# Rescheduling the shared expert's last down projection on the tensor engine, around the start of the routed-expert steps

A Trainium2 kernel in raw Bass, reviewed for correctness before it was run.

## The reference

~~~python
import math
import jax, jax.numpy as jnp
from jax import lax
import numpy as np
D_MODEL = 1024
BATCH = 1
SEQ = 128
DEPTH = 2
DEC_BATCH = 1
DEC_SEQ = 256
PAST_LEN = 128
GRID_W = 64
D_CONV = D_MODEL // 4
D_HYENA = D_MODEL // 4
D_ATTN = D_MODEL - D_CONV - D_HYENA
DIFF_DK = 64
N_HEADS = D_ATTN // (2 * DIFF_DK)
DIFF_DV = 2 * DIFF_DK
IN_COLS = 2 * D_CONV + 3 * D_HYENA + 3 * D_ATTN
CONV_WIDTH = 31
SHORT_WIDTH = 3
HYENA_ORDER = 2
HYENA_EMB = 17
HYENA_BANDS = (HYENA_EMB - 1) // 2
HYENA_HIDDEN = 64
HYENA_MIN_DECAY = math.log(1e-2) / 1.5
HYENA_MAX_DECAY = math.log(1e-2) / 0.3
N_EXPERTS = 64
TOP_K = 8
N_GROUPS = 8
TOPK_GROUPS = 4
GROUP_SCORE_TOP = 2
D_EXPERT = 256
D_SHARED = 256
ROUTED_SCALE = 2.5
EXPERT_BLOCK = 128
Q_BLOCK = 128
ROPE_BASE = 10000.0
EPS = 1e-6
N_MOD = 6
kernel_name = 'diff_hymba_flow_step'
def rms_norm(x, g):
    x32 = x.astype(jnp.float32)
    y = x32 * lax.rsqrt(jnp.mean(x32 * x32, axis=-1, keepdims=True) + EPS)
    return y.astype(x.dtype) * g
def layer_norm(x, g, b):
    x32 = x.astype(jnp.float32)
    mu = jnp.mean(x32, axis=-1, keepdims=True)
    var = jnp.mean(jnp.square(x32 - mu), axis=-1, keepdims=True)
    return ((x32 - mu) * lax.rsqrt(var + EPS)).astype(x.dtype) * g + b
def dwconv(x, w, b):
    pad = (w.shape[0] - 1) // 2
    y = lax.conv_general_dilated(x, w[:, None, :], window_strides=(1,), padding=[(pad, pad)],
                                 dimension_numbers=('NWC', 'WIO', 'NWC'),
                                 feature_group_count=x.shape[-1])
    return y + b
def conformer_group(u, p):
    a = u[..., :D_CONV] * jax.nn.sigmoid(u[..., D_CONV:])
    a = dwconv(a, p['conv_w'], p['conv_b'])
    a = layer_norm(a, p['conv_ln_g'], p['conv_ln_b'])
    return jax.nn.silu(a)
def hyena_filter_spectrum(L, p):
    f32 = jnp.float32
    t = jnp.linspace(0.0, 1.0, L, dtype=f32)
    bands = jnp.linspace(1e-4, HYENA_BANDS - 1, HYENA_BANDS, dtype=f32)
    ang = (2.0 * math.pi / L) * jnp.arange(L, dtype=f32)[:, None] * bands[None, :]
    feats = jnp.concatenate([t[:, None], jnp.cos(ang), -jnp.sin(ang)], axis=-1)
    fr = p['hy_freq'].astype(f32)
    hid = jnp.sin(fr * (feats @ p['hy_w1'].astype(f32) + p['hy_b1'].astype(f32)))
    hid = jnp.sin(fr * (hid @ p['hy_w2'].astype(f32) + p['hy_b2'].astype(f32)))
    filt = (hid @ p['hy_w3'].astype(f32)).reshape(L, 2, HYENA_ORDER, D_HYENA)
    deltas = jnp.abs(jnp.linspace(HYENA_MIN_DECAY, HYENA_MAX_DECAY, D_HYENA, dtype=f32))
    window = jnp.exp(-t[:, None] * deltas[None, :])
    filt = filt * window[:, None, None, :]
    fwd, bwd = filt[:, 0], filt[:, 1]
    k = jnp.concatenate([fwd, jnp.zeros((1, HYENA_ORDER, D_HYENA), f32), bwd[:0:-1]], axis=0)
    return jnp.fft.rfft(k, axis=0)
def hyena_group(u, p):
    L = u.shape[1]
    u = dwconv(u, p['hy_short_w'], p['hy_short_b'])
    v, x1, x2 = jnp.split(u, 3, axis=-1)
    kf = hyena_filter_spectrum(L, p)
    z = v.astype(jnp.float32)
    for o, gate in enumerate((x1, x2)):
        spec = jnp.fft.rfft(z, n=2 * L, axis=1)
        conv = jnp.fft.irfft(spec * kf[None, :, o, :], n=2 * L, axis=1)[:, :L]
        z = gate.astype(jnp.float32) * (conv + p['hy_bias'][o].astype(jnp.float32) * z)
    return z.astype(u.dtype)
def axial_angles(L):
    rows = L // GRID_W
    row = jnp.repeat(jnp.arange(rows), GRID_W).astype(jnp.float32)
    col = jnp.tile(jnp.arange(GRID_W), rows).astype(jnp.float32)
    n = DIFF_DK // 4
    inv = ROPE_BASE ** (-jnp.arange(n, dtype=jnp.float32) / n)
    return row[:, None] * inv[None, :], col[:, None] * inv[None, :]
def rope_half(x, ang):
    x1, x2 = jnp.split(x, 2, axis=-1)
    cos, sin = jnp.cos(ang), jnp.sin(ang)
    return jnp.concatenate([x1 * cos - x2 * sin, x1 * sin + x2 * cos], axis=-1)
def apply_axial_rope(x, ang):
    ang_r, ang_c = ang
    x32 = x.astype(jnp.float32)
    half = DIFF_DK // 2
    out = jnp.concatenate([rope_half(x32[..., :half], ang_r[:, None, :]),
                           rope_half(x32[..., half:], ang_c[:, None, :])], axis=-1)
    return out.astype(x.dtype)
def diff_attention(q, k, v, lam):
    B, H, Lq = q.shape[:3]
    nb = Lq // Q_BLOCK
    scale = DIFF_DK ** -0.5
    k32 = k.astype(jnp.float32)
    v32 = v.astype(jnp.float32)
    qb = jnp.moveaxis(q.astype(jnp.float32).reshape(B, H, nb, Q_BLOCK, 2, DIFF_DK), 2, 0)
    def block(qi):
        s = jnp.einsum('bhqcd,bhkcd->cbhqk', qi, k32) * scale
        pr = jax.nn.softmax(s, axis=-1)
        return jnp.einsum('bhqk,bhkd->bhqd', pr[0] - lam * pr[1], v32)
    o = lax.map(block, qb)
    return jnp.moveaxis(o, 0, 2).reshape(B, H, Lq, DIFF_DV)
def mixer(h, p, l, ctx_kv, ang):
    B, L, _ = h.shape
    u = h @ p['w_in']
    u_a = u[..., :2 * D_CONV]
    u_b = u[..., 2 * D_CONV:2 * D_CONV + 3 * D_HYENA]
    u_c = u[..., 2 * D_CONV + 3 * D_HYENA:]
    y_a = conformer_group(u_a, p)
    y_b = hyena_group(u_b, p)
    q, k, v = jnp.split(u_c, 3, axis=-1)
    q = q.reshape(B, L, N_HEADS, 2, DIFF_DK).transpose(0, 2, 1, 3, 4)
    k = k.reshape(B, L, N_HEADS, 2, DIFF_DK).transpose(0, 2, 1, 3, 4)
    v = v.reshape(B, L, N_HEADS, DIFF_DV).transpose(0, 2, 1, 3)
    if ang is not None:
        q = apply_axial_rope(q, ang)
        k = apply_axial_rope(k, ang)
    if ctx_kv is None:
        k_all, v_all = k, v
    else:
        k_all = jnp.concatenate([ctx_kv[0].astype(k.dtype), k], axis=2)
        v_all = jnp.concatenate([ctx_kv[1].astype(v.dtype), v], axis=2)
    lam_init = 0.8 - 0.6 * math.exp(-0.3 * l)
    f32 = jnp.float32
    lam = (jnp.exp(jnp.sum(p['lam_q1'].astype(f32) * p['lam_k1'].astype(f32)))
           - jnp.exp(jnp.sum(p['lam_q2'].astype(f32) * p['lam_k2'].astype(f32))) + lam_init)
    o = diff_attention(q, k_all, v_all, lam).astype(h.dtype)
    o = rms_norm(o, p['subln_g']) * (1.0 - lam_init)
    o = o.transpose(0, 2, 1, 3).reshape(B, L, D_ATTN)
    y = jnp.concatenate([y_a, y_b, o], axis=-1) @ p['w_out']
    return y, k, v
def swiglu(x, wg, wu, wd):
    return (jax.nn.silu(x @ wg) * (x @ wu)) @ wd
def moe(h, p):
    T, D = h.shape
    f32 = jnp.float32
    s = jax.nn.sigmoid(h.astype(f32) @ p['router_w'].astype(f32))
    sel = s + p['router_b'].astype(f32)
    per_group = N_EXPERTS // N_GROUPS
    gscore = lax.top_k(sel.reshape(T, N_GROUPS, per_group), GROUP_SCORE_TOP)[0].sum(-1)
    _, gidx = lax.top_k(gscore, TOPK_GROUPS)
    gmask = jnp.any(gidx[:, :, None] == jnp.arange(N_GROUPS)[None, None, :], axis=1)
    masked = jnp.where(jnp.repeat(gmask, per_group, axis=1), sel, -jnp.inf)
    _, eidx = lax.top_k(masked, TOP_K)
    w = jnp.take_along_axis(s, eidx, axis=1)
    w = w / jnp.sum(w, axis=-1, keepdims=True) * ROUTED_SCALE
    N = T * TOP_K
    flat_e = eidx.reshape(N)
    flat_tok = jnp.repeat(jnp.arange(T), TOP_K)
    flat_w = w.reshape(N)
    order = jnp.argsort(flat_e)
    se, stok, sw = flat_e[order], flat_tok[order], flat_w[order]
    counts = jnp.bincount(flat_e, length=N_EXPERTS)
    starts = jnp.cumsum(counts) - counts
    pcounts = ((counts + EXPERT_BLOCK - 1) // EXPERT_BLOCK) * EXPERT_BLOCK
    pend = jnp.cumsum(pcounts)
    pstart = pend - pcounts
    dest = pstart[se] + (jnp.arange(N) - starts[se])
    n_blocks = -(-N // EXPERT_BLOCK) + N_EXPERTS
    P = n_blocks * EXPERT_BLOCK
    x_buf = jnp.zeros((P, D), h.dtype).at[dest].set(h[stok])
    w_buf = jnp.zeros((P,), f32).at[dest].set(sw)
    tok_buf = jnp.full((P,), T, jnp.int32).at[dest].set(stok.astype(jnp.int32))
    block_e = jnp.minimum(jnp.searchsorted(pend, jnp.arange(n_blocks) * EXPERT_BLOCK, side='right'),
                          N_EXPERTS - 1)
    wg, wu, wd = p['exp_w_gate'], p['exp_w_up'], p['exp_w_down']
    def expert_block(args):
        xb, e = args
        return swiglu(xb, wg[e], wu[e], wd[e])
    y_buf = lax.map(expert_block, (x_buf.reshape(n_blocks, EXPERT_BLOCK, D), block_e)).reshape(P, D)
    routed = jax.ops.segment_sum(y_buf.astype(f32) * w_buf[:, None], tok_buf, num_segments=T + 1)[:T]
    shared = swiglu(h, p['sh_w_gate'], p['sh_w_up'], p['sh_w_down'])
    return (shared.astype(f32) + routed).astype(h.dtype)
def trunk_layer(x, cond, p, l, ctx_kv, ang):
    mod = cond @ p['w_mod'] + p['b_mod']
    sh1, sc1, g1, sh2, sc2, g2 = jnp.split(mod[:, None, :], N_MOD, axis=-1)
    h = rms_norm(x, p['g_pre_mix']) * (1.0 + sc1) + sh1
    y, k, v = mixer(h, p, l, ctx_kv, ang)
    x = x + g1 * rms_norm(y, p['g_post_mix'])
    h = rms_norm(x, p['g_pre_ffn']) * (1.0 + sc2) + sh2
    B, L, D = x.shape
    y = moe(h.reshape(B * L, D), p).reshape(B, L, D)
    x = x + g2 * rms_norm(y, p['g_post_ffn'])
    return x, k, v
def setup_inputs(seed: int = 0) -> dict:
    key = jax.random.key(seed)
    ks = iter(jax.random.split(key, 48))
    def nrm(shape, scale=1.0):
        return jax.random.normal(next(ks), shape, jnp.float32) * scale
    def gain(shape):
        return 1.0 + nrm(shape, 0.05)
    D = D_MODEL
    return {
        'x_prompt': nrm((BATCH, SEQ, D)),
        'x_sample': nrm((DEC_BATCH, DEC_SEQ, D)),
        'cache_k': nrm((DEC_BATCH, DEPTH, N_HEADS, PAST_LEN, 2 * DIFF_DK)),
        'cache_v': nrm((DEC_BATCH, DEPTH, N_HEADS, PAST_LEN, DIFF_DV)),
        'c': nrm((DEC_BATCH, D)),
        'c_ctx': nrm((D,)),
        'w_mod': nrm((DEPTH, D, N_MOD * D), 0.5 * D ** -0.5),
        'b_mod': nrm((DEPTH, N_MOD * D), 0.02),
        'g_pre_mix': gain((DEPTH, D)),
        'g_post_mix': gain((DEPTH, D)),
        'g_pre_ffn': gain((DEPTH, D)),
        'g_post_ffn': gain((DEPTH, D)),
        'w_in': nrm((DEPTH, D, IN_COLS), D ** -0.5),
        'w_out': nrm((DEPTH, D_CONV + D_HYENA + D_ATTN, D), D ** -0.5),
        'conv_w': nrm((DEPTH, CONV_WIDTH, D_CONV), CONV_WIDTH ** -0.5),
        'conv_b': nrm((DEPTH, D_CONV), 0.02),
        'conv_ln_g': gain((DEPTH, D_CONV)),
        'conv_ln_b': nrm((DEPTH, D_CONV), 0.02),
        'hy_short_w': nrm((DEPTH, SHORT_WIDTH, 3 * D_HYENA), SHORT_WIDTH ** -0.5),
        'hy_short_b': nrm((DEPTH, 3 * D_HYENA), 0.02),
        'hy_w1': nrm((DEPTH, HYENA_EMB, HYENA_HIDDEN), HYENA_EMB ** -0.5),
        'hy_b1': nrm((DEPTH, HYENA_HIDDEN), 0.02),
        'hy_w2': nrm((DEPTH, HYENA_HIDDEN, HYENA_HIDDEN), HYENA_HIDDEN ** -0.5),
        'hy_b2': nrm((DEPTH, HYENA_HIDDEN), 0.02),
        'hy_freq': gain((DEPTH, HYENA_HIDDEN)),
        'hy_w3': nrm((DEPTH, HYENA_HIDDEN, 2 * HYENA_ORDER * D_HYENA), 0.05 * HYENA_HIDDEN ** -0.5),
        'hy_bias': nrm((DEPTH, HYENA_ORDER, D_HYENA), 1.0),
        'lam_q1': nrm((DEPTH, DIFF_DK), 0.1),
        'lam_k1': nrm((DEPTH, DIFF_DK), 0.1),
        'lam_q2': nrm((DEPTH, DIFF_DK), 0.1),
        'lam_k2': nrm((DEPTH, DIFF_DK), 0.1),
        'subln_g': gain((DEPTH, DIFF_DV)),
        'router_w': nrm((DEPTH, D, N_EXPERTS), D ** -0.5),
        'router_b': nrm((DEPTH, N_EXPERTS), 0.01),
        'exp_w_gate': nrm((DEPTH, N_EXPERTS, D, D_EXPERT), D ** -0.5),
        'exp_w_up': nrm((DEPTH, N_EXPERTS, D, D_EXPERT), D ** -0.5),
        'exp_w_down': nrm((DEPTH, N_EXPERTS, D_EXPERT, D), D_EXPERT ** -0.5),
        'sh_w_gate': nrm((DEPTH, D, D_SHARED), D ** -0.5),
        'sh_w_up': nrm((DEPTH, D, D_SHARED), D ** -0.5),
        'sh_w_down': nrm((DEPTH, D_SHARED, D), D_SHARED ** -0.5),
    }
def reference(x_prompt, x_sample, cache_k, cache_v, c, c_ctx, w_mod, b_mod, g_pre_mix, g_post_mix,
              g_pre_ffn, g_post_ffn, w_in, w_out, conv_w, conv_b, conv_ln_g, conv_ln_b, hy_short_w,
              hy_short_b, hy_w1, hy_b1, hy_w2, hy_b2, hy_freq, hy_w3, hy_bias, lam_q1, lam_k1, lam_q2,
              lam_k2, subln_g, router_w, router_b, exp_w_gate, exp_w_up, exp_w_down, sh_w_gate,
              sh_w_up, sh_w_down):
    def params(l):
        return {
            'w_mod': w_mod[l], 'b_mod': b_mod[l],
            'g_pre_mix': g_pre_mix[l], 'g_post_mix': g_post_mix[l],
            'g_pre_ffn': g_pre_ffn[l], 'g_post_ffn': g_post_ffn[l],
            'w_in': w_in[l], 'w_out': w_out[l],
            'conv_w': conv_w[l], 'conv_b': conv_b[l], 'conv_ln_g': conv_ln_g[l], 'conv_ln_b': conv_ln_b[l],
            'hy_short_w': hy_short_w[l], 'hy_short_b': hy_short_b[l],
            'hy_w1': hy_w1[l], 'hy_b1': hy_b1[l], 'hy_w2': hy_w2[l], 'hy_b2': hy_b2[l],
            'hy_freq': hy_freq[l], 'hy_w3': hy_w3[l], 'hy_bias': hy_bias[l],
            'lam_q1': lam_q1[l], 'lam_k1': lam_k1[l], 'lam_q2': lam_q2[l], 'lam_k2': lam_k2[l],
            'subln_g': subln_g[l],
            'router_w': router_w[l], 'router_b': router_b[l],
            'exp_w_gate': exp_w_gate[l], 'exp_w_up': exp_w_up[l], 'exp_w_down': exp_w_down[l],
            'sh_w_gate': sh_w_gate[l], 'sh_w_up': sh_w_up[l], 'sh_w_down': sh_w_down[l],
        }
    cond_ctx = jax.nn.silu(c_ctx)[None, :]
    x = x_prompt
    ctx_k, ctx_v = [], []
    for l in range(DEPTH):
        x, k, v = trunk_layer(x, cond_ctx, params(l), l, None, None)
        b, nh, L = k.shape[:3]
        ctx_k.append(k.reshape(b, nh, L, 2 * DIFF_DK))
        ctx_v.append(v)
    y_prompt = x
    new_cache_k = jnp.stack(ctx_k, axis=1)
    new_cache_v = jnp.stack(ctx_v, axis=1)
    cond_lat = jax.nn.silu(c)
    ang = axial_angles(x_sample.shape[1])
    x = x_sample
    for l in range(DEPTH):
        ck = cache_k[:, l]
        ck = ck.reshape(ck.shape[0], N_HEADS, ck.shape[2], 2, DIFF_DK)
        x, _, _ = trunk_layer(x, cond_lat, params(l), l, (ck, cache_v[:, l]), ang)
    y_sample = x
    return (y_prompt, y_sample, new_cache_k, new_cache_v)
_drawn_inputs = setup_inputs
def setup_inputs(seed=0):
    import zlib
    import numpy as np
    out = dict(_drawn_inputs(seed))
    spreads = {}
    factors = {}
    for name, (base, spread) in spreads.items():
        noise = np.random.default_rng([zlib.crc32(name.encode()), seed]).standard_normal(out[name].shape)
        drawn = base * np.exp(spread * noise) if base else spread * noise
        out[name] = __import__('jax').numpy.asarray(drawn.astype(out[name].dtype))
    for name, factor in factors.items():
        out[name] = (out[name] * factor).astype(out[name].dtype)
    return out
~~~

## The kernel before

This version passed the check below.

Parts that the change does not touch are left out, as marked.

~~~python
import math
from contextlib import ExitStack
import concourse.bass as bass
from concourse import mybir
F32 = mybir.dt.float32
F32R = mybir.dt.float32r
ALU = mybir.AluOpType
ACT = mybir.ActivationFunctionType
AX = mybir.AxisListType.X
P = 128
DM = 1024
KD = DM // P
DEPTH = 2
NT = 3
TOK = NT * P
SEG = ((0, 128, 0), (128, 256, 1))
NH = 4
DK = 64
CW = 31
CPAD = CW // 2
CBW = CPAD + 128 + CPAD + 256 + CPAD
RWW = 1 + 128 + 1 + 256 + 1
CAW = CBW - CW + 1
NE = 64
DE = 256
EPS = 1e-6
NMOD = 12
MT = 32
SLOTS = 3
CHW = 4096
EXW = 3 * KD * DE
NBUF = 4
NPAIR, NFULL = 30, 4
NU = NPAIR + NFULL
LSTN, SORTN = 4, 10
BIG = 1.0e30
REPL = -3.0e38
NONE = 1024.0
MAGIC = 12582912.0
SEC = ("sh1", "sc1", "g1", "sh2", "sc2", "g2")
UTILES = ("a0", "g0", "a1", "g1", "v0", "v1", "x10", "x11", "x20", "x21")
CONST = {}
# ... lines 43 to 48 left out
NCONST = _n
FIRST = CONST["cond"][1]
PAR = {}
# ... lines 52 to 57 left out
NPAR = _n
# ... lines 59 to 70 left out
def build(nc, I, O):
    lam_init = [0.8 - 0.6 * math.exp(-0.3 * l) for l in range(DEPTH)]
    with ExitStack() as ctx:
        def sb(name, shape, dt=F32, c=ctx):
            return c.enter_context(nc.sbuf_tensor(name, shape, dt))
        X = sb("X", [P, NT, DM])
        with ExitStack() as ht:
            HT = sb("HT", [P, KD, TOK], c=ht)
        YH = sb("YH", [P, DM], F32R)
        YL = sb("YL", [P, DM], F32R)
        SCAT = sb("SCAT", [P, 2, TOK], F32R)
        sb("unused", [P, KD * TOK - 2 * DM - 2 * TOK])
        RING = sb("RING", [P, SLOTS * CHW])
        GROW = sb("GROW", [P, 2, DM])
        CST = sb("CST", [P, NCONST])
        PR = sb("PR", [P, NPAR])
        COND = sb("COND", [P, KD, MT + 6])
        FOLD = sb("FOLD", [P, 8])
        MODC = sb("MODC", [P, 6, KD, 2])
        MODR = sb("MODR", [P, 6, KD, 2])
        ASC = sb("ASC", [P, 2, KD, 2])
        GC = sb("GC", [P, 2, KD, 2])
        ST = sb("ST", [P, 64])
        HALF = sb("HALF", [P, 6])
        SCR = sb("SCR", [P, 1088])
        RSM = sb("RSM", [P, 176])
        NRD = sb("NRD", [P, DEPTH], mybir.dt.int32)
        h_rows = nc.dram_tensor("h_rows", [TOK, DM], F32, kind="Internal").ap()
        PASSED = sb("PASSED", [1, 8])
        with ExitStack() as mx:
            QKV = sb("QKV", [P, NT, 3 * 512], c=mx)
            YT = sb("YT", [P, 8, TOK], c=mx)
            RW = sb("RW", [P, 6, RWW], c=mx)
            CO = sb("CO", [P, 6, TOK], c=mx)
            CB = sb("CB", [P, 2, CBW], c=mx)
            CA = sb("CA", [P, 2, CAW], c=mx)
            SG = sb("SG", [P, 2, TOK], c=mx)
            KSYS = sb("KSYS", [P, NT * 1536], c=mx)
            QT = sb("QT", [P, NH, TOK], c=mx)
            KT = sb("KT", [P, NH, 512], c=mx)
            VC = sb("VC", [P, NH, P], c=mx)
        with ExitStack() as me:
            with ExitStack() as hs:
                HTOK = sb("HTOK", [P, NT, DM], c=hs)
# ... lines 115 to 117 left out
            ACTV = sb("ACTV", [P, DE], c=me)[:, :]
            SGM = sb("SGM", [P, DE], c=me)[:, :]
            XG = sb("XG", [P, 2, DM], c=me)
            EX2 = sb("EX2", [P, 2, KD, P], c=me)
            AT = sb("AT", [P, 2, P], c=me)
            ONEHOT = sb("ONEHOT", [P, 2, NT, P], F32R, c=me)
            WB = sb("WB", [P, 2 * EXW], c=me)
            SW = sb("SW", [P, NT, 2 * NE], c=me)
            STK = sb("STK", [P, NT, P], c=me)
            PERM = sb("PERM", [P, 2 * NE], c=me)
            POSS = sb("POSS", [P, NT, NE], c=me)
            POSF = sb("POSF", [P, NT, NE], c=me)
            WFLAT = sb("WFLAT", [P, NT, NE], c=me)
            WS = sb("WS", [P, NT, NU, 6], F32R, c=me)
            LSTW = sb("LSTW", [P, NU], c=me)
            LSTT = sb("LSTT", [P, NU], c=me)
            IDX = sb("IDX", [P, NU], mybir.dt.int32, c=me)
            ORD = sb("ORD", [P, NE], mybir.dt.int32, c=me)
            RKM = sb("RKM", [P, 2 * NE], c=me)
            CAPR = sb("CAPR", [P, NE], c=me)
            PMOD = sb("PMOD", [P, 1], c=me)
            LF = sb("LF", [P, 2], c=me)
            IDXF = sb("IDXF", [P, 1], mybir.dt.int32, c=me)
            RHF = sb("RHF", [P, NT, 2], c=me)
            PCOL = sb("PCOL", [P, NT], c=me)
        RS3 = SCR[:, 0:192].rearrange("p (t e) -> p t e", t=NT)
        SEL = SCR[:, 192:384].rearrange("p (t e) -> p t e", t=NT)
# ... lines 145 to 147 left out
        MSK = SCR[:, 384:576].rearrange("p (t e) -> p t e", t=NT)
        SELM = SCR[:, 768:960].rearrange("p (t e) -> p t e", t=NT)
        KEYR = SCR[:, 960:1024]
        CMPR = SCR[:, 1024:1088]
        GSC = RSM[:, 0:24].rearrange("p (t g) -> p t g", t=NT)
        RNK = RSM[:, 24:48].rearrange("p (t g) -> p t g", t=NT)
        PEN = RSM[:, 48:72].rearrange("p (t g) -> p t g", t=NT)
        TOP = RSM[:, 72:96].rearrange("p (t g) -> p t g", t=NT)
        SUM, RCP = RSM[:, 96:99], RSM[:, 99:102]
        KEYC, RANK = RSM[:, 102:103], RSM[:, 103:104]
        OVER = RSM[:, 104:168]
        YHb, YLb = (YH, YH1), (YL, YL1)
        PSB = ctx.enter_context(nc.psum_tensor("PSB", [P, 8 * 512], F32))
        PS = [PSB[:, i * 512:(i + 1) * 512] for i in range(8)]
# ... lines 162 to 168 left out
        CN = CB[:, :, :].rearrange("p a b -> p (a b)")[:, 0:2 * TOK].rearrange("p (c n) -> p c n", c=2)
        KS = KSYS[:, 0:NT * 1024].rearrange("p (q a o n) -> p q a o n", q=NT, a=2, o=2)
        YS = KSYS[:, NT * 1024:NT * 1536].rearrange("p (q a n) -> p q a n", q=NT, a=2)
        FLT = QKV[:, :, :].rearrange("p a b -> p (a b)")
        FA = FLT[:, 0:1536].rearrange("p (t n) -> p t n", t=NT)
        FB = FLT[:, 1536:3072].rearrange("p (t n) -> p t n", t=NT)
        FW, BW = FLT[:, 3072:3584], FLT[:, 3584:4096]
        HID = CO[0:64, :, :]
        FRS = ST[0:64, 40:43]
        w3a = PAR["w3"][0]
        FEATS, W1 = PR[64:81, w3a:w3a + TOK], PR[64:81, w3a + TOK:w3a + TOK + 64]
        HTF = HT[:, :, :].rearrange("p k t -> p (k t)")
        EX = HTF[:, 0:1536].rearrange("p (b c n) -> p b c n", b=2, c=2)
        MROWS = (GROW[:, 0, :],) + (CO[:, :, :].rearrange("p a b -> p (a b)")[:, 0:DM],) * 3
        SQ = QT[:, :, :].rearrange("p a b -> p (a b)")
        PD = HTF[:, 1536:2304].rearrange("p (b n) -> p b n", b=2)
        PT = HTF[:, 2304:3072].rearrange("p (b n) -> p b n", b=2)
        RWF = RW[:, :, :].rearrange("p a b -> p (a b)")
        ZT = RWF[:, 0:768].rearrange("p (t n) -> p t n", t=NT)
        M1 = RWF[:, 768:1280].rearrange("p (a n) -> p a n", a=2)
        M2 = RWF[:, 1280:1792].rearrange("p (a n) -> p a n", a=2)
        ON = RWF[:, 1792:2048].rearrange("p (b n) -> p b n", b=2)
        RP = YT[:, 4:8, :].rearrange("p a b -> p (a b)")
        XN = (YT[:, :, :].rearrange("p a b -> p (a b)").rearrange("p (t d) -> p t d", t=NT),
              FLT[:, 0:NT * DM].rearrange("p (t d) -> p t d", t=NT))
        XNK = [x.rearrange("p t (q k) -> p t k q", k=KD) for x in XN]
        FTB = ((0, 2, 4), (4, 4, 4))
        YB = ((6, 0, 2), (0, 2, 4))
# ... lines 197 to 206 left out
        WIDE = (30, 31) + tuple(range(0, 6)) + (32,) + tuple(range(11, 18)) + (33,) + tuple(range(6, 11)) + tuple(range(18, 30))
# ... lines 208 to 211 left out
        OWNER = {0: -1}
# ... lines 213 to 218 left out
        def sem(name):
            if name not in sems:
                sems[name] = ctx.enter_context(nc.semaphore(name))
# ... lines 222 to 261 left out
        K_FILT, K_AU, K_DU, K_CV, K_SC, K_ROPE, K_LN, K_ZS, K_GATE, K_P = (
            12, 23, 4, 64, 36, 24, 15, 24, 8, 48)
        ORDER = (4, 5, 6, 7, 8, 9, 0, 1, 2, 3) + tuple(range(10, 19))
        PLACE = {n: i for i, n in enumerate(ORDER)}
        SLOT_USE = (
# ... lines 267 to 272 left out
        BEHIND = {3: 1, 7: 4, 8: 5, 9: 6, 10: 7, 11: 8, 12: 10, 13: 11, 14: 12, 15: 13, 19: 16, 20: 17, 21: 18, 22: 19, 23: 20}
        SLOT_OF = {key: (a, i + 1) for a, use in enumerate(SLOT_USE) for i, key in enumerate(use)}
        SECS = ((0, 2), (2, 6), (6, 8), (8, 12))
        GROUP = {s_: g_ for g_, (a_, b_) in enumerate(SECS) for s_ in range(a_, b_)}
# ... lines 277 to 284 left out
        AUC = {}
# ... lines 286 to 292 left out
        NUN = len(units)
# ... lines 294 to 508 left out
        def _(pe):
# ... lines 510 to 612 left out
                    mm = nc.tensor.matmul(PS[2][:, 0:TOK], cst("mean"), CN[:, c, :], start=(c == 0), stop=(c == 1))
                mm.then_inc(pe_ln, 1)
            def conv_var(l):
                pe.wait_ge(d_ln, K_LN * l + 4)
                for t in range(NT):
                    for c in range(2):
                        mm = nc.tensor.matmul(PS[2][:, t:t + 1], SG[:, c, t * P:(t + 1) * P], cst("mean")[:, 0:1],
                                              start=(c == 0), stop=(c == 1))
                mm.then_inc(pe_ln, 1)
            def conv_root(l):
                pe.wait_ge(p_pow, POW[l, "cn"][0])
                for t in range(NT):
                    mm = nc.tensor.matmul(PS[5][:, t * P:(t + 1) * P], ST[:, 60 + t:61 + t].to_broadcast([P, P]), ident,
                                          start=True, stop=True)
                mm.then_inc(pe_ln, 1)
            def qk_turn(l, c, h):
                n = NH * c + h
                if n == 0:
                    pe.wait_ge(d_gate, K_GATE * (l + 1))
                if h == 0:
                    pe.wait_ge(d_rope, K_ROPE * l + 12 * (c + 1))
                if n >= 2:
                    pe.wait_ge(a_qk, 12 * l + (n - 1 if n < 6 else 4 + 2 * (n - 5)))
                for t in range(NT):
                    mm = nc.tensor.transpose(PS[n % 2][:, t * P:(t + 1) * P],
                                             QKV[:, t, 512 * c + h * P:512 * c + (h + 1) * P], ident)
                mm.then_inc(pe_qk, 1)
            def gate_rows(l, r, cond):
                if cond == 1:
                    pe.wait_ge(a_grow, 4 * (2 * l + r) + 2)
                for k in range(KD):
                    mm = nc.tensor.matmul(PS[(2, 4)[r] + k // 4][:, (k % 4) * P:(k % 4 + 1) * P],
                                          GC[:, r, k, cond:cond + 1].to_broadcast([P, P]), ident,
                                          start=True, stop=True)
                mm.then_inc(pe_grow, 1)
            def to_features(l, r, t):
                pe.wait_ge(d_xn, 6 * l + 3 * r + t + 1)
                if r == 1 and t > 0:
                    features_done(l, 1, t - 1)
                for half in range(2):
                    for k in range(4):
                        mm = nc.tensor.transpose(PS[FTB[r][t] + half][:, k * P:(k + 1) * P], XNK[r][:, t, 4 * half + k, :], ident)
                    mm.then_inc(pe_hT, 1)
            def features_done(l, r, t):
                pe.wait_ge(a_hT, 24 * l + 12 * r + 4 * (t + 1))
                pe.wait_ge(d_hT, 24 * l + 12 * r + 4 * (t + 1))
            def to_tokens(l, t):
                features_done(l, 1, t)
                for half in range(2):
                    for k in range(4):
                        mm = nc.tensor.transpose(PS[YB[0][t] + half][:, k * P:(k + 1) * P],
                                                 HT[:, 4 * half + k, t * P:(t + 1) * P], ident)
                    mm.then_inc(pe_tk, 1)
            def router(l, t):
                features_done(l, 1, t)
                if t == 0:
                    pe.wait_ge(a_tk, 6 * l + 2)
                rw = par("rw").rearrange("p (k e) -> p k e", k=KD)
                for k in range(KD):
                    mm = nc.tensor.matmul(PS[7][:, t * NE:(t + 1) * NE], HT[:, k, t * P:(t + 1) * P], rw[:, k, :],
                                          start=(k == 0), stop=(k == KD - 1))
                if t == NT - 1:
                    mm.then_inc(pe_rt, 1)
            def w_out(l, t, hf, first=0, last=8):
                if first == 0:
                    a, count = SLOT_OF[l, f"o{hf}"]
                    pe.wait_ge(chunk_in[a], 16 * count)
                w = chunk[SLOT_OF[l, f"o{hf}"][0]].rearrange("p (f n) -> p f n", f=8)
                for f in range(first, last):
                    mm = nc.tensor.matmul(PS[YB[0][t] + hf][:, :], YT[:, f, t * P:(t + 1) * P], w[:, f, :],
                                          start=(f == 0), stop=(f == 7))
                if last == 8:
                    mm.then_inc(pe_y, 1)
            def w_out_piece(l, p):
                if p == 0:
                    pe.wait_ge(a_OT, NUN * l + 4)
                    pe.wait_ge(d_ln, K_LN * (l + 1))
                w_out(l, 0, p // 4, 2 * (p % 4), 2 * (p % 4) + 2)
            def u_free(l, i):
                if i < 3:
                    return
                n = ORDER[i - 3]
                if n in (0, 2):
                    pe.wait_ge(d_u, K_DU * l + n + 2)
                else:
                    pe.wait_ge(a_u, K_AU * l + au(n))
            def u_tile(l, i):
                n = ORDER[i]
                name = f"f{n // 4}" if n < 10 else f"t{(n - 10) // 3}"
                a, count = SLOT_OF[l, name]
                pe.wait_ge(chunk_in[a], 16 * count)
                u_free(l, i)
                if n < 10:
                    w = RING[:, a * CHW + (n % 4) * DM:a * CHW + (n % 4 + 1) * DM].rearrange("p (k f) -> p k f", k=KD)
                    for k in range(KD):
                        mm = nc.tensor.matmul(PS[3 + i % 3][:, 0:TOK], w[:, k, :], HT[:, k, :], start=(k == 0), stop=(k == KD - 1))
                else:
                    w = RING[:, a * CHW:(a + 1) * CHW].rearrange("p (k n) -> p k n", k=KD)
                    t = (n - 10) % 3
                    for k in range(KD):
                        mm = nc.tensor.matmul(PS[3 + i % 3][:, :], HT[:, k, t * P:(t + 1) * P], w[:, k, :],
                                              start=(k == 0), stop=(k == KD - 1))
                mm.then_inc(pe_u, 1)
            def gate_up(job, e, k):
                for n, c, cap, tiles in job:
                    for s0, w in tiles:
                        mm = nc.tensor.matmul(PS[6][s0:s0 + w, :].rearrange("p (w f) -> p w f", w=2), e[:, k, s0:s0 + w],
                                              rawgu[n % NBUF][:, k], start=(k == 0), stop=(k == KD - 1))
                return mm
            def down(job, hf, dst):
                for j in range(2):
                    for n, c, cap, tiles in job:
                        for s0, w in tiles:
                            mm = nc.tensor.matmul(dst[s0:s0 + w, :], AT[:, j, s0:s0 + w], rawdn[n % NBUF][:, hf, j],
                                                  start=(j == 0), stop=(j == 1))
                return mm
            def flip():
                for j in range(2):
                    mm = nc.tensor.transpose(PS[7][:, j * P:(j + 1) * P], ACTV.rearrange("p (q j) -> p j q", j=2)[:, j, :], ident)
                return mm
            SHARED = ((0, 0, P, ((0, P),)),)
            def lists(l, s):
                pe.wait_ge(d_oh, 2 * (NU * l + s + 1))
                u = WIDE[s]
                for t in range(NT):
                    if u < NPAIR:
                        mm = nc.tensor.matmul(PS[7][:, 256:262], ONEHOT[:, s % 2, t, :], WS[:, t, u, :],
                                              start=(t == 0), stop=(t == NT - 1))
                    else:
                        mm = nc.tensor.matmul(PS[7][:, 258:262], ONEHOT[:, s % 2, t, :], WS[:, t, u, 2:6],
                                              start=(t == 0), stop=(t == NT - 1))
                mm.then_inc(pe_list, 1)
            def rows(l, s, h):
                if h == 0:
                    pe.wait_ge(rows_in[s % 2], 16 * (len(range(s % 2, NU, 2)) * l + s // 2 + 1))
                else:
                    pe.wait_ge(e_low, NU * l + s + 1)
                for c in range(4):
                    k = 4 * h + c
                    mm = nc.tensor.transpose(PS[7][:, c * P:(c + 1) * P], XG[:, s % 2, k * P:(k + 1) * P], ident)
                mm.then_inc(pe_rows, 1)
            def scatter(l, s, pieces):
                if 0 in pieces:
                    pe.wait_ge(d_yl, 2 * (NU * l + s + 1))
                    pe.wait_ge(p_scat, NU * l + s + 1)
                for piece in pieces:
                    t, hf = divmod(piece, 2)
                    cols = slice(hf * 512, (hf + 1) * 512)
                    w = SCAT[:, s % 2, t * P:(t + 1) * P]
                    nc.tensor.matmul(PS[piece][:, :], w, YHb[s % 2][:, cols], start=False, stop=False, skip_group_check=True)
                    mm = nc.tensor.matmul(PS[piece][:, :], w, YLb[s % 2][:, cols], start=False, stop=True, skip_group_check=True)
                if 5 in pieces:
                    mm.then_inc(pe_sc, 1)
            def step(l, s):
                job = JOBS[s]
                k = 0
                for n, c, cap, tiles in job:
                    pe.wait_ge(gu_in[n % NBUF], 32 * loads(l, n))
                pe.wait_ge(e_low, NU * l + s + 1)
                pe.wait_ge(e_high, NU * l + s + 1)
                if s > 0:
                    pe.wait_ge(d_yl, 2 * (NU * l + s) - 1)
                for k in range(KD):
                    mm = gate_up(job, EX2[:, s % 2], k)
                    if k == 2 and s + 1 < NU:
                        if s > 0:
                            pe.wait_ge(d_yl, 2 * (NU * l + s))
                        rows(l, s + 1, 0)
                    if k == 5 and s + 1 < NU:
                        rows(l, s + 1, 1)
                mm.then_inc(pe_gu, 1)
                if s + 1 < NU:
                    pe.wait_ge(e_high, NU * l + s + 2)
                if s + 3 < NU:
                    lists(l, s + 3)
                if s > 0:
                    scatter(l, s - 1, (0, 1, 2, 3))
                pe.wait_ge(d_act, NU * l + s + 1)
                if s + 3 < NU:
                    pe.wait_ge(d_lst, LSTN * (NU * l + s + 4))
                flip().then_inc(pe_at, 1)
                if s > 0:
                    scatter(l, s - 1, (4, 5))
                for n, c, cap, tiles in job:
                    pe.wait_ge(dn_in[n % NBUF], 16 * loads(l, n))
                pe.wait_ge(a_at, NU * l + s + 1)
                down(job, 0, PS[6]).then_inc(pe_dn, 1)
                down(job, 1, PS[7]).then_inc(pe_dn, 1)
            def shared_up(l, t):
                if t == 0:
                    pe.wait_ge(gu_in[0], 32 * loads(l, 0))
                for k in range(KD):
                    mm = gate_up(SHARED, HT[:, :, t * P:(t + 1) * P], k)
                mm.then_inc(sh_gu, 1)
            def shared_flip(l, t):
                if t == 0:
                    pe.wait_ge(a_rt, l + 1)
                pe.wait_ge(sh_act, NT * l + t + 1)
                flip().then_inc(sh_at, 1)
            def shared_down(l, t, hf):
                if t == 0 and hf == 0:
                    pe.wait_ge(dn_in[0], 16 * loads(l, 0))
                if t == 2 and hf == 0:
                    pe.wait_ge(a_grow, 8 * (l + 1))
                pe.wait_ge(sh_ah, NT * l + t + 1)
                mm = down(SHARED, hf, PS[2 * t + hf])
                if hf == 1:
                    mm.then_inc(sh_dn, 1)
            def mixture_pe(l):
                pe.wait_ge(a_tk, 6 * (l + 1))
                shared_flip(l, 0)
                shared_up(l, 1)
                pe.wait_ge(d_sel, l + 1)
                for a in range(NT):
                    for c in range(a + 1):
                        nc.tensor.matmul(PS[4][:, a * NE:(a + 1) * NE], cst("before") if c == a else cst("mean"), SELM[:, c, :],
                                         start=(c == 0), stop=(c == a))
                for c in range(NT):
                    nc.tensor.matmul(PS[4][:, 192:256], cst("mean"), SELM[:, c, :], start=(c == 0), stop=(c == NT - 1))
                for c in range(NT):
                    for h in range(2):
                        mm = nc.tensor.matmul(PS[4][h * NE:(h + 1) * NE, 256:257], SELM[:, c, :], cst("mean")[:, 0:1],
                                              start=(c == 0), stop=(c == NT - 1))
                mm.then_inc(pe_cnt, 1)
                shared_down(l, 0, 0)
                pe.wait_ge(d_sw, l + 1)
                for t in range(NT):
                    mm = nc.tensor.transpose(PS[5][:, t * P:(t + 1) * P], SW[:, t, :], ident)
                mm.then_inc(pe_sw, 1)
                shared_down(l, 0, 1)
                pe.wait_ge(d_perm, l + 1)
                pe.wait_ge(a_stk, l + 1)
                nc.tensor.matmul(PS[4][:, 384:448], PMOD[:, 0:1].to_broadcast([P, P]), PERM[:, 0:NE], start=True, stop=True)
                for t in range(NT):
                    nc.tensor.matmul(PS[4][:, t * P:(t + 1) * P], STK[:, t, :], PERM[:, :], start=True, stop=True)
                mm = nc.tensor.matmul(PS[4][:, 448:512], KEYC[:, 0:1].to_broadcast([P, P]), PERM[:, 0:NE], start=True, stop=True)
                mm.then_inc(pe_perm, 1)
                shared_flip(l, 1)
                shared_up(l, 2)
                pe.wait_ge(sh_ah, NT * l + 2)
                lists(l, 0)
                pe.wait_ge(d_sort, SORTN * (l + 1))
                gate_rows(l, 1, 0)
                shared_down(l, 1, 0)
                shared_down(l, 1, 1)
                pe.wait_ge(d_lst, LSTN * (NU * l + 1))
                lists(l, 1)
                pe.wait_ge(d_lst, LSTN * (NU * l + 2))
                shared_flip(l, 2)
                gate_rows(l, 1, 1)
                pe.wait_ge(sh_ah, NT * l + 3)
                lists(l, 2)
                pe.wait_ge(d_lst, LSTN * (NU * l + 3))
                shared_down(l, 2, 0)
                rows(l, 0, 0)
                shared_down(l, 2, 1)
                rows(l, 0, 1)
                for s in range(NU):
                    step(l, s)
                scatter(l, NU - 1, range(6))
                pe.wait_ge(d_nrd, l + 1)
                rounds, gone = turns(pe, l)
                if l == 0:
                    pe.wait_ge(d_yl, 2 * NU * (l + 1))
                    nc.tensor.matmul(PS[7][:, 0:2], ident, ident[:, 0:2], start=True, stop=True).then_inc(m.sc, 1)
                with pe.If(rounds > 0):
                    with pe.Fori(0, rounds) as r:
                        with pe.Fori(0, NE) as c:
                            n = (r + gone) * NE + c + 1
                            pe.wait_ge(m.onehot, NT * n)
                            for t in range(NT):
                                mm = nc.tensor.matmul(PS[7][:, 0:2], ONEHOT[:, 0, t, :].bitcast(F32), RHF[:, t, :], start=(t == 0), stop=(t == NT - 1))
                            mm.then_inc(m.lists, 1)
                            pe.wait_ge(m.lst, 3 * n)
                            pe.wait_ge(m.rows_in, 16 * n)
                            for k in range(KD):
                                mm = nc.tensor.transpose(PS[6 + k // 4][:, (k % 4) * P:(k % 4 + 1) * P], XG[:, 0, k * P:(k + 1) * P], ident)
                            mm.then_inc(m.rows, 1)
                            pe.wait_ge(m.e, 2 * n)
                            pe.wait_ge(m.w_in, 48 * n)
                            for k in range(KD):
                                mm = gate_up(SHARED, EX2[:, 0], k)
                            mm.then_inc(m.gu, 1)
                            pe.wait_ge(m.act, n)
                            flip().then_inc(m.at, 1)
                            pe.wait_ge(m.a, n)
                            down(SHARED, 0, PS[6])
                            down(SHARED, 1, PS[7]).then_inc(m.dn, 1)
                            pe.wait_ge(m.yl, 2 * n)
                            pe.wait_ge(m.scat, n)
                            for piece in range(6):
                                t, hf = divmod(piece, 2)
                                cols = slice(hf * 512, (hf + 1) * 512)
                                w = SCAT[:, 0, t * P:(t + 1) * P]
                                nc.tensor.matmul(PS[piece][:, :], w, YH[:, cols], start=False, stop=False, skip_group_check=True)
                                mm = nc.tensor.matmul(PS[piece][:, :], w, YL[:, cols], start=False, stop=True, skip_group_check=True)
                            mm.then_inc(m.sc, 1)
            for l in range(DEPTH):
                if l == 0:
                    pe.wait_ge(const_in, 16)
                    mod_chunk(0)
                    mod_chunk(1)
                    hidden(l, 0)
                    mod_chunk(2)
                    hidden(l, 1)
                    pe.wait_ge(d_arg, 8)
                    for t in range(NT):
                        to_features(l, 0, t)
                    mod_chunk(3)
                    mod_columns(0)
                else:
                    for t in range(NT):
                        to_features(l, 0, t)
                features_done(l, 0, 2)
                for i in range(19):
                    u_tile(l, i)
                    if l > 0 and i < 2:
                        hidden(l, i)
                    if 2 <= i < 5:
                        filters(l, i - 2)
                    if 5 <= i < 8:
                        spectra(l, i - 5)
                    if i in (8, 13):
                        z_turn(l, i // 10)
                    if i in (9, 14):
                        z_spectra(l, i // 10)
                    if i in (11, 16):
                        z_conv(l, (i - 10) // 5)
                    if i == 16:
                        conv_mean(l)
                    if i == 17:
                        conv_var(l)
                    if i >= 17:
                        for h in range(NH):
                            qk_turn(l, i - 17, h)
                pe.wait_ge(a_u, K_AU * (l + 1))
                pe.wait_ge(a_qk, 12 * (l + 1))
                pe.wait_ge(ctx_in, 32 * (l + 1))
                pe.wait_ge(d_gate, K_GATE * (l + 1))
                pe.wait_ge(d_ln, K_LN * l + 5)
                for i in range(NUN + 2):
                    if i < NUN:
                        t, h = units[i]
                        k0, kn = keys(t)
                        if i >= 1:
                            pe.wait_ge(a_exp, 2 * (NUN * l + i))
                        for c in range(2):
                            mm = nc.tensor.matmul(PS[c][:, 0:kn * P],
                                                  QT[c * DK:(c + 1) * DK, h, t * P:(t + 1) * P],
                                                  KT[c * DK:(c + 1) * DK, h, k0:k0 + kn * P], start=True, stop=True)
                        mm.then_inc(pe_S, 1)
                    if 1 <= i <= NUN:
                        u = i - 1
                        t, h = units[u]
                        k0, kn = keys(t)
                        pe.wait_ge(d_P, K_P * l + 4 * u + 3)
                        for k in range(kn):
                            mm = nc.tensor.transpose(PS[2][:, k * P:(k + 1) * P], PD[:, u % 2, k * P:(k + 1) * P], ident)
                        mm.then_inc(pe_PT, 1)
                    if i == 2:
                        conv_root(l)
                    j, g = fill(l, i)
                    if g is not None:
                        pe.wait_ge(d_ln, K_LN * l + 7)
                        mod_columns(g)
                    if j is not None:
                        mod_chunk(j)
                    for p in pieces(l, i):
                        w_out_piece(l, p)
                    if 1 <= i <= NUN:
                        pe.wait_ge(a_PT, NUN * l + u + 1)
                        if u >= 1:
                            pe.wait_ge(d_on, NUN * l + u)
                        for k in range(kn):
                            if t == 0:
                                v = QKV[:, 0, 1024 + h * P:1024 + (h + 1) * P]
                            elif k == 0:
                                v = VC[:, h, :]
                            else:
                                v = QKV[:, k, 1024 + h * P:1024 + (h + 1) * P]
                            mm = nc.tensor.matmul(PS[3][:, 0:P], PT[:, u % 2, k * P:(k + 1) * P], v,
                                                  start=(k == 0), stop=(k == kn - 1))
                        mm.then_inc(pe_O, 1)
                    if i >= 2:
                        u = i - 2
                        pe.wait_ge(d_on, NUN * l + u + 1)
                        if u >= 1:
                            pe.wait_ge(a_OT, NUN * l + u)
                        nc.tensor.transpose(PS[4][:, 0:P], ON[:, u % 2, :], ident).then_inc(pe_OT, 1)
                pe.wait_ge(d_mod, 8 * (l + 1))
                gate_rows(l, 0, 0)
                for p in range(4 if l == 0 else 7, 8):
                    w_out_piece(l, p)
                gate_rows(l, 0, 1)
                pe.wait_ge(a_OT, NUN * (l + 1))
                w_out(l, 1, 0)
                w_out(l, 1, 1)
                to_features(l, 1, 0)
                pe.wait_ge(a_grow, 8 * l + 4)
                w_out(l, 2, 0)
                to_tokens(l, 0)
                w_out(l, 2, 1)
                to_features(l, 1, 1)
                router(l, 0)
                to_tokens(l, 1)
                router(l, 1)
                shared_up(l, 0)
                to_features(l, 1, 2)
                router(l, 2)
                to_tokens(l, 2)
                mixture_pe(l)
        @block.scalar
        def _(act):
            own = Own(act)
            sc = nc.scalar
            def grow(l, r, cond):
                g = GROW[:, :, :].rearrange("t c (q k) -> t c k q", k=KD)
                act.wait_ge(pe_grow, 2 * (2 * l + r) + cond + 1)
                for b in range(2):
                    own.sig(sc.activation(g[:, cond, 4 * b:4 * b + 4, :],
                                          PS[(2, 4)[r] + b][:, :].rearrange("t (k q) -> t k q", k=4), ACT.Copy), a_grow)
            def squares(l, r, t):
                if l + r > 0:
                    act.wait_ge(d_x, 6 * l + 3 * r - 3 + t + 1)
                else:
                    act.wait_ge(x_in, 16)
                own.wait(a_ss)
                own.wait(a_yss)
                own.sig(sc.activation(SQ[:, 0:DM], X[:, t, :], ACT.Square, accum_out=ST[:, t:t + 1]), a_ss)
                own.wait(a_ss)
                act.wait_ge(p_half, 3)
                own.sig(sc.activation(ST[:, 3 + t:4 + t], ST[:, t:t + 1], ACT.Identity, bias=HALF[:, 4:5], scale=1.0 / DM), a_ms)
            def features(l, r, t):
# ... lines 1046 to 1260 left out
        def _(dve):
# ... lines 1262 to 1530 left out
            def rope(l, c):
                for t in (1, 2):
# ... lines 1533 to 1537 left out
                    T = [RP[:, j * 256:(j + 1) * 256].rearrange("p (g h i) -> p g h i", g=8, h=2) for j in range(4)]
# ... lines 1539 to 1700 left out
_EXPERTS = ("exp_w_gate", "exp_w_up", "exp_w_down", "sh_w_gate", "sh_w_up", "sh_w_down")
_OUTS = (("op", (1, 128, 1024)), ("os", (1, 256, 1024)), ("ok", (1, 2, 4, 128, 128)), ("ov", (1, 2, 4, 128, 128)))
def _constants():
    import numpy as np
    c = {"ident": np.eye(P), "mean": np.full((P, P), 1.0 / 256), "tri": np.tile((np.arange(8)[None] < np.arange(8)[:, None]).reshape(1, 64), (P, 1))}
# ... lines 1706 to 1726 left out
    c["iota"] = np.tile(np.arange(TOK), (P, 1))
# ... lines 1728 to 1735 left out
def kernel(**inputs):
# ... lines 1737 to 1792 left out
    ins = {n: nc.dram_tensor(f"in_{n}", a.shape, F32, kind="ExternalInput").ap() for n, a in arrays.items()}
    outs = {n: nc.dram_tensor(f"out_{n}", s, F32, kind="ExternalOutput").ap() for n, s in _OUTS}
# ... lines 1795 to 1798 left out
~~~

## The change

The shared expert's down projection for the third token tile used to be interleaved with the row transposes that prepare the first routed step: half 0 before both, half 1 between them. The change moves its two halves into step 0, into the two places where later steps run the previous step's scatter matmuls. The first routed step's rows and gate/up matmuls can then start earlier. The tensor engine also gets useful work while it waits for the activation and for the transposed activation of step 0.

~~~diff
--- before.py
+++ after.py
@@ -786,14 +786,18 @@
                 if s + 3 < NU:
                     lists(l, s + 3)
                 if s > 0:
                     scatter(l, s - 1, (0, 1, 2, 3))
+                else:
+                    shared_down(l, 2, 0)
                 pe.wait_ge(d_act, NU * l + s + 1)
                 if s + 3 < NU:
                     pe.wait_ge(d_lst, LSTN * (NU * l + s + 4))
                 flip().then_inc(pe_at, 1)
                 if s > 0:
                     scatter(l, s - 1, (4, 5))
+                else:
+                    shared_down(l, 2, 1)
                 for n, c, cap, tiles in job:
                     pe.wait_ge(dn_in[n % NBUF], 16 * loads(l, n))
                 pe.wait_ge(a_at, NU * l + s + 1)
                 down(job, 0, PS[6]).then_inc(pe_dn, 1)
@@ -862,11 +866,9 @@
                 gate_rows(l, 1, 1)
                 pe.wait_ge(sh_ah, NT * l + 3)
                 lists(l, 2)
                 pe.wait_ge(d_lst, LSTN * (NU * l + 3))
-                shared_down(l, 2, 0)
                 rows(l, 0, 0)
-                shared_down(l, 2, 1)
                 rows(l, 0, 1)
                 for s in range(NU):
                     step(l, s)
                 scatter(l, NU - 1, range(6))
~~~

## The check

The check is the build for the chip, then a run in the instruction-level simulator with its race detector on. The run must end, and the outputs must be finite and agree with the reference within bounds. The ways it can end:

A. it passes
B. a data race: two accesses to the same memory (SBUF, PSUM or DRAM) that nothing orders, a PSUM bank conflict among them
C. a semaphore race: a wait that different increments can meet, or an increment or clear that is not ordered with a wait and can change what the wait sees
D. deadlock or hang: instructions wait on each other for ever, whether the build finds the cycle, the simulator stops, or the run times out
E. NaN or inf turns up in an output or on the way
F. wrong values: finite, but they differ from the reference by more than the check allows
G. a read of memory that was never written or still holds another tile's data, or an access out of bounds
H. the build refuses the kernel: no space, an operand or instruction that the hardware rules do not allow, or a check of the builder such as low-precision accumulation
I. the chip stops the program with an error

## The review, before the run

The change touches only the tensor engine's program, so every wait on the other engines is the one that suited the old order. The moved matmuls read `AT` and `rawdn[0]` and write `PS[4]` and `PS[5]`.

**`AT`, the riskiest place.** `AT` is a single buffer, `AT = sb("AT", [P, 2, P], c=me)`.
- `shared_flip(l, 2)` puts the shared activation of tile 2 in `PS[7]`. The copy into `AT` is signalled by `sh_ah`, which reaches `NT * l + 3`.
- `down(SHARED, hf, PS[2 * t + hf])` then reads `AT[:, j, 0:128]` for j = 0 and 1. Both halves need all of it.
- The next writer is step 0. `flip().then_inc(pe_at, 1)` releases the copy of `PS[7]` into `AT`, which is signalled back by `a_at`.

In the old order both shared halves preceded that flip. TensorE completes matmuls in program order (the Trainium skill, "TensorE: Matmul & The Clock Gate"), so `pe_at = NU*l + 1` also proved that `AT` was free. Later steps rely on the same property, because `down(job, 1, PS[7])` of step s-1 precedes the flip of step s.

In the new order `shared_down(l, 2, 0)` stands before the flip and is covered. `shared_down(l, 2, 1)` stands after it. With l = 0 and s = 0, the flip takes `pe_at` to 1 and the copy may start writing job 0's activation into `AT`. At the same time the PE issues two 512-column matmuls that read `AT` as the shared activation.

The PE's own waits on this path do not help. `sh_ah >= 3` was met long before, and `a_at >= 1` comes only after the shared half. The scatter that occupies this slot in later steps is harmless there, because it reads `SCAT`, `YHb` and `YLb` and never `AT`.

The only signal that could order the overwrite after this read is `sh_dn`. The ACT body is not shown. A `sh_dn >= NT*(l+1)` wait before step 0's copy would close the hole. The old order made such a wait redundant, and `sh_dn` is already needed to free `rawdn[0]`. If the wait is absent, the PE read and the write of `AT` are unordered in both layers. If timing also loses, tile 2's columns 512–1023 would use the wrong activation.

**`PS[4]`, `PS[5]`.** `gate_rows(l, 1, 0/1)` writes them and ACT drains them. `pe.wait_ge(a_grow, 8 * (l + 1))` travels with the first moved half and precedes the second in program order. The first scatter into these banks is `scatter(l, 0, (4, 5))` in step 1, after both bases. Each base opens with `start=(j == 0)`, so accumulation is correct. Safe.

**`PS[7]`.** `pe.wait_ge(sh_ah, NT * l + 3)` stays before `lists(l, 2)`, and `d_lst` stays before `rows(l, 0, 0)`. The moved matmuls do not write this bank. Safe.

**`PS[6]`.** Step 0's gate/up overwrites tile 2's `shared_up` result. `sh_act` was awaited in `shared_flip(l, 2)`. Safe.

**Weights.** `rawdn[0]` holds the shared expert, n = 0, and its next tenant is n = 4. `WIDE` begins with 30 and 31, both at or above `NPAIR`, which implies single-expert steps using n = 1 and n = 2. Buffer 0 is then first reloaded for step 2. A load waiting for the later `sh_dn` cannot block step 0.

**Counts.** Each layer still calls `shared_down` six times and raises `sh_dn` three times. The `else` branches run only at s = 0. `pe_at`, `pe_dn` and `pe_sc` are unchanged.

**Deadlock.** The moved halves wait only on `a_grow` and `sh_ah`, both produced before step 0's work. A cycle would need a hidden wait on `sh_dn` ahead of `d_act` or of step 1's row gather. That is possible but unlikely.

**Shapes, dtypes, unwritten reads.** The operands are the same as before, so nothing new arises.

The place that deserves the least trust is `shared_down(l, 2, 1)` after `flip().then_inc(pe_at, 1)`.

Chances: A 18%, B 68%, C 1%, D 6%, E 1%, F 4%, G 1%, H 0.5%, I 0.5%.

Forecast: B.

## The result

The version failed with a data race.

~~~text
RaceCondition: Single-core race (core 0)
WRITE(AT) without proper synchronization with prior op READ(AT) which is PE instruction #783, but this WRITE is only synchronized with PE instructions through #782.
Prior Instruction I-4505 :  PE Matmult wait:S[sh_ah]>=3 out=[dt.float32@PSB_set+2560:[[4096, 128], [1, 512]]] in=[dt.float32@RING_set+4608:[[12288, 128], [1, 512]], dt.float32@AT_set:[[256, 128], [1, 128]]] start_tensor_calc=True stop_tensor_calc=False tile_size=(128, 128) tile_position=(0, 0) 
Current Instruction I-10784 : ACT Activation wait:S[pe_at]>=1 out=[dt.float32@AT_set:[[256, 128], [1, 256]]] in=[dt.float32@PSB_set+3584:[[4096, 128], [1, 256]], 0, 1, 0] func=ActivationFunctionType.Copy  update:S[a_at]++1
~~~

## The repair

A later version passed the same check. Against the failing version:

~~~diff
--- before.py
+++ after.py
@@ -782,27 +782,25 @@
                         rows(l, s + 1, 1)
                 mm.then_inc(pe_gu, 1)
                 if s + 1 < NU:
                     pe.wait_ge(e_high, NU * l + s + 2)
                 if s + 3 < NU:
                     lists(l, s + 3)
                 if s > 0:
                     scatter(l, s - 1, (0, 1, 2, 3))
                 else:
-                    shared_down(l, 2, 0)
+                    shared_down(l, 2, 1)
                 pe.wait_ge(d_act, NU * l + s + 1)
                 if s + 3 < NU:
                     pe.wait_ge(d_lst, LSTN * (NU * l + s + 4))
                 flip().then_inc(pe_at, 1)
                 if s > 0:
                     scatter(l, s - 1, (4, 5))
-                else:
-                    shared_down(l, 2, 1)
                 for n, c, cap, tiles in job:
                     pe.wait_ge(dn_in[n % NBUF], 16 * loads(l, n))
                 pe.wait_ge(a_at, NU * l + s + 1)
                 down(job, 0, PS[6]).then_inc(pe_dn, 1)
                 down(job, 1, PS[7]).then_inc(pe_dn, 1)
             def shared_up(l, t):
                 if t == 0:
                     pe.wait_ge(gu_in[0], 32 * loads(l, 0))
                 for k in range(KD):
@@ -861,18 +859,19 @@
                 shared_down(l, 1, 1)
                 pe.wait_ge(d_lst, LSTN * (NU * l + 1))
                 lists(l, 1)
                 pe.wait_ge(d_lst, LSTN * (NU * l + 2))
                 shared_flip(l, 2)
                 gate_rows(l, 1, 1)
                 pe.wait_ge(sh_ah, NT * l + 3)
                 lists(l, 2)
                 pe.wait_ge(d_lst, LSTN * (NU * l + 3))
+                shared_down(l, 2, 0)
                 rows(l, 0, 0)
                 rows(l, 0, 1)
                 for s in range(NU):
                     step(l, s)
                 scatter(l, NU - 1, range(6))
                 pe.wait_ge(d_nrd, l + 1)
                 rounds, gone = turns(pe, l)
                 if l == 0:
                     pe.wait_ge(d_yl, 2 * NU * (l + 1))
~~~

## Which parts matter

Each of these was run through the same check:

- only the part of the repair at lines 791 to 791 (from `shared_down(l, 2, 0)`) of the failing version: failed with a data race ("RaceCondition: Single-core race (core 0) / WRITE(RING) without proper synchronization with prior op READ(RING) which is PE instruction #783, but this WRITE is only synchronized with PE instructions through #780. The current op is SDMA packets on HWDGE queue of SP (qSPDynamicHW) engines 0,1,2,3,4,5,6,7,8,9,10,11,12,13,14,15 (#49 on engine 0). / Prior Instruction I-4504 :  PE Matmult wait:S[sh_ah]>=3 out=[dt.float32@PSB_set+2560:[[4096, 128], [1, 512]]] in=[dt.float32@RING_set+4608:[[12288, 128], [1, 512]], dt.float32@AT_set:[[256, 128], [1, 128]]] start_t")
- only the part of the repair at lines 798 to 799 (from `else:`) of the failing version: deadlocked ("DeadlockException: Deadlock detected! / simulate(): machine quiescent with 15 timeline(s) still parked — deadlock: /   core 0 I-10800: parked on SemWait { wait: SyncWait { sync_type: semaphore, id: 151, ant_name: Some("pe_dn"), wait_mode: sem_ge_imm, wait_value: Some(5), wait_reg: None }, receive_overhead_ns: 4 }")
- only the part of the repair at lines 870 to 870 (from `rows(l, 0, 0)`) of the failing version: failed with a data race, as before
- the repair without its part at lines 791 to 791 (from `shared_down(l, 2, 0)`) of the failing version: deadlocked ("DeadlockException: Deadlock detected! / simulate(): machine quiescent with 15 timeline(s) still parked — deadlock: /   core 0 I-10808: parked on SemWait { wait: SyncWait { sync_type: semaphore, id: 151, ant_name: Some("pe_dn"), wait_mode: sem_ge_imm, wait_value: Some(5), wait_reg: None }, receive_overhead_ns: 4 }")
- the repair without its part at lines 798 to 799 (from `else:`) of the failing version: failed with a data race ("RaceCondition: Single-core race (core 0) / WRITE(RING) without proper synchronization with prior op READ(RING) which is PE instruction #785, but this WRITE is only synchronized with PE instructions through #782. The current op is SDMA packets on HWDGE queue of SP (qSPDynamicHW) engines 0,1,2,3,4,5,6,7,8,9,10,11,12,13,14,15 (#49 on engine 0). / Prior Instruction I-4508 :  PE Matmult wait:S[sh_ah]>=3 out=[dt.float32@PSB_set+2560:[[4096, 128], [1, 512]]] in=[dt.float32@RING_set+4608:[[12288, 128], [1, 512]], dt.float32@AT_set:[[256, 128], [1, 128]]] start_t")
- the repair without its part at lines 870 to 870 (from `rows(l, 0, 0)`) of the failing version: gave wrong values ("output 0 (1, 128, 1024): relative error 9.229e-07 (under 2e-2 is asked for); farthest at (0, 39, 555): 2.172760486602783 for 2.1727521419525146 / output 1 (1, 256, 1024): relative error 3.195e-01 (under 2e-2 is asked for); farthest at (0, 251, 493): -1.842730164527893 for 2.340916633605957 / output 2 (1, 2, 4, 128, 128): relative error 8.148e-07 (under 2e-2 is asked for); farthest at (0, 1, 1, 122, 35): 1.5354489088058472 for 1.53544282913208")

## Why

**The fault.** `AT` exists once. `shared_down` reads it through `down`, as `AT[:, j, s0:s0 + w]`, and each half needs both j. In the failing version step 0 issues these on the tensor engine, in this order:

1. `shared_down(l, 2, 0)`
2. `flip().then_inc(pe_at, 1)`
3. `shared_down(l, 2, 1)`

The flip's increment is what releases the ACT copy that puts job 0's transposed activation into `AT`. The message shows that copy waiting on `S[pe_at]>=1` and writing all 256 columns of `AT`. Nothing holds it until item 3 has read.

**The arithmetic of the message.** The prior read writes `PSB_set+2560`, and 2560 / 512 = 5. That is `PS[2 * t + hf]` with t = 2 and hf = 1. Its `AT` operand has no offset and it starts the accumulation, so it is the j = 0 matmul. `sh_ah>=3` is `NT * l + 3` for l = 0. `flip` issues two transposes and the increment rides on the second. So "through #782" is the end of the flip, and #783 is the very next matmul.

In the old order both shared halves preceded the flip. The same `pe_at` value then also proved that `AT` had been read.

**What the repair does.** It has three parts:

- Lines 798 to 799 remove the read after the flip. This takes away the fault.
- Line 791 puts that same half, `shared_down(l, 2, 1)`, before the flip.
- Line 870 gives back half 0, which line 791 displaced.

This is a cure, not a silencing. Both reads again precede the flip in the PE's program, and matmuls complete in program order.

**What the runs of parts show.**

- Line 870 alone leaves the race as it was, because half 1 still follows the flip.
- Lines 798 to 799 alone drop half 1 and, with it, the third `sh_dn` increment of layer 0. So does the repair without line 791. Both deadlock, and the one parked wait that is printed (of 15) is on `pe_dn` at 5. `step` raises `pe_dn` twice, so 5 is the first `down` of s = 2. In code order the PE's `gu_in` and `dn_in` waits for step 2 come first, then that `down`, and the parked instruction waits for the `down`. The likely chain is that the reload of the shared expert's down weights in the ring buffer waits for `sh_dn`, so the down weights of n = 4 for step 2 never arrive. The loader's code and the PE's own parked wait are not printed.
- Line 791 alone, and the repair without lines 798 to 799, run half 1 twice. The first run gives the third `sh_dn` increment too early. The race reported is then on RING: the reload is ordered only through #780 (or #782), and the second half 1 begins at #783 (or #785). The gap of three fits the two flip transposes between them. The `AT` hazard should remain there, but the run stopped at RING first.
- The repair without line 870 never computes half 0. `PS[4]` never gets its base, and the scatters run with `start=False`. The worst element is sample token 251, which is row 379 overall and so tile 2, at column 493, inside columns 0 to 511. Output 0 is right.

So lines 798 to 799 remove the race, and the other two parts keep both halves executed exactly once.

**Not settled.** Keeping half 0 in step 0 and issuing both halves before the flip should also be clean (not run). So should an ACT wait on `sh_dn` before step 0's copy (not run). No run shows whether the race changed any value.

## On a chip

It could do harm on a chip. The PE and ScalarE run independently and only a semaphore orders them (the Trainium skill, "Trainium Architecture — The Big Picture"), so the copy may overwrite `AT` before half 1 has loaded it, which would spoil tile 2's columns 512 to 1023. How often the copy would win is shown by nothing here.

## The review in hindsight

The review was right, in letter and in place. The deciding step was to ask what `pe_at` proved before and after the move: "In the old order both shared halves preceded that flip", and then "`shared_down(l, 2, 1)` stands after it". It also contrasted the scatter that normally fills the slot, which "never" reads `AT`. The message confirms this instruction for instruction.

It held back some probability for a hidden `sh_dn` wait in the ACT code, which was fair. The message shows the copy waiting on `pe_at` and ordered only through the end of the flip. Its reading that buffer 0 is reloaded for step 2 agrees with the deadlocks at `pe_dn` 5 in the partial runs. No real flaw.

## What to carry to other kernels

When an instruction is moved to after a semaphore increment on its own engine, list every buffer that the increment frees for, or announces as ready to, another engine, and check whether the moved instruction reads or writes any of them. A slot that is safe for one kind of work, such as a scatter reading other buffers, is not thereby safe for work that reads the buffer being handed over. If the moved work carries an increment of its own, keep it executed exactly once: dropping it here deadlocked, and doubling it freed a weight buffer too early.
